# A change to a kernel

A Trainium2 kernel in raw Bass for eight cores. Each change is traced through the code before it is run; then its result is given, and at the end why.

## The inputs

From the reference program:

~~~python
D_MODEL = 1024
BATCH = 4
SEQ = 8192
DEPTH = 1
HEAD_DIM = 64
A_Q_HEADS = 8
A_KV_HEADS = 2
A_HALF_WINDOW = 128
B_HEADS = 8
B_PATTERNS = ((128, 1), (512, 4), (2048, 16))
D_FF = 2816
ROPE_THETA = 10000.0
NORM_EPS = 1e-6
FFN_RES_WEIGHT = 0.5
A_Q_W = A_Q_HEADS * HEAD_DIM
A_KV_W = A_KV_HEADS * HEAD_DIM
B_W = B_HEADS * HEAD_DIM
IN_W = A_Q_W + 2 * A_KV_W + 3 * B_W
MIX_W = A_Q_W + B_W
def setup_inputs(seed: int = 0) -> dict:
    key = jax.random.key(seed)
    ks = jax.random.split(key, 16)
    f32 = jnp.float32
    nrm = lambda k, shape, scale: jax.random.normal(k, shape, f32) * scale
    gain = lambda k: 1.0 + 0.02 * jax.random.normal(k, (DEPTH, D_MODEL), f32)
    x = jax.random.normal(ks[0], (BATCH, SEQ, D_MODEL), f32)
    offsets = jax.random.randint(ks[1], (BATCH, 1), 0, 4096, dtype=jnp.int32)
    positions = (jnp.arange(SEQ, dtype=jnp.int32)[None, :] + offsets).astype(jnp.int32)
    return {
        "x": x,
        "positions": positions,
        "norm_ffn1": gain(ks[2]),
        "w_gate1": nrm(ks[3], (DEPTH, D_MODEL, D_FF), D_MODEL ** -0.5),
        "w_up1": nrm(ks[4], (DEPTH, D_MODEL, D_FF), D_MODEL ** -0.5),
        "w_down1": nrm(ks[5], (DEPTH, D_FF, D_MODEL), D_FF ** -0.5),
        "norm_mix": gain(ks[6]),
        "w_in": nrm(ks[7], (DEPTH, D_MODEL, IN_W), D_MODEL ** -0.5),
        "a_sink": nrm(ks[8], (DEPTH, A_Q_HEADS), 0.5),
        "w_out": nrm(ks[9], (DEPTH, MIX_W, D_MODEL), MIX_W ** -0.5),
        "norm_ffn2": gain(ks[10]),
        "w_gate2": nrm(ks[11], (DEPTH, D_MODEL, D_FF), D_MODEL ** -0.5),
        "w_up2": nrm(ks[12], (DEPTH, D_MODEL, D_FF), D_MODEL ** -0.5),
        "w_down2": nrm(ks[13], (DEPTH, D_FF, D_MODEL), D_FF ** -0.5),
        "norm_final": 1.0 + 0.02 * jax.random.normal(ks[14], (D_MODEL,), f32),
    }
~~~

## The kernel

This version passes the check below. Parts that the changes do not touch are left out, as marked.

~~~python
import contextlib
import math
import numpy as np
import concourse.bass as bass
import concourse.mybir as mybir
from concourse.bass_utils import run_bass_kernel_spmd
F32 = mybir.dt.float32
BF16 = mybir.dt.bfloat16
I32 = mybir.dt.int32
ALU = mybir.AluOpType
AF = mybir.ActivationFunctionType
P = 128
DM = 1024
DFF = 2816
NFC = 22
# ... lines 16 to 19 left out
LOC = 5120
TT = 512
EPS = 1e-6
INW = 2304
# ... lines 24 to 54 left out
def piece(kind, k, q, col, n, kn, blk, outs):
    return dict(kind=kind, k=k, q=q, col=col, n=n, kn=kn, blk=blk, outs=outs)
def batches_b(hf):
# ... lines 58 to 60 left out
    def d1(jj, col, left, right, kn=P):
# ... lines 62 to 65 left out
        if left and right:
            dims = [[q_at(ma + 8) - q_at(ma), 2], [32, 16], [1, 8]]
        else:
            dims = [[32, 16], [1, 8]]
# ... lines 70 to 75 left out
        t0 = -64 + 128 * j if kn == P else 0
        return piece("d1", (t0 - kt0, 1), (q_at(ma) - q_at(qm0), dims), col, n, kn, jj, outs)
    def d4(b, jj, col, left, right, kn=P):
# ... lines 79 to 81 left out
        k0 = 4 * (-64 + 128 * j) + b if kn == P else b
        qd = [[512, 2], [1, P]] if left and right else [[1, P]]
        od = [[32, 2], [P, 4], [1, 32]] if left and right else [[P, 4], [1, 32]]
        return piece("d4", (k0 - kt0, 4), (tl * 512 + b * P, qd), col, n, kn, 17 + 5 * b + jj, [(col, [[1, n]], b, tl * 32, od)])
    def d16(a, b, which, col, kn=P):
        r = 4 * a + b
        m0 = {"L": (64, 192)[hf], "R": (-64, 64)[hf]}[which]
        t0 = 16 * m0 + r if kn == P else r
        blk = 37 + 2 * r + (1 if which == "L" else 0)
        return piece("d16", (t0 - kt0, 16), (b * P + a * 32, [[512, 4], [1, 32]]), col, P, kn, blk, [(col, [[1, P]], b, a * P, [[1, P]])])
    def batch(pieces, kn, masks):
        res.append(dict(pieces=pieces, kn=kn, n=sum(p["n"] for p in pieces), masks=masks))
    for g in range(4):
        ps = [d1(4 * g + i + 1, 256 * i, 1, 1) for i in range(4 if g < 3 else 3)]
        masks = [(0, "LR1", [[0, len(ps)], [1, 256]])]
        if g == 3:
            ps.append(d1(16, 768, 1, 0))
            if hf:
                ps.append(d1(0, 896, 0, 1))
                masks = [(0, "LR1", [[0, 4], [1, 256]])]
            else:
                masks.append((768, "LR1", [[1, P]]))
        batch(ps, P, masks)
    if hf == 0:
        batch([d1(0, 0, 0, 1, 64)] + [d4(b, 0, P + P * b, 0, 1, 64) for b in range(4)], 64,
              [(0, "H1", [[1, P]]), (P, "H4", [[0, 4], [1, P]])])
    for b in range(4):
        ps = [d4(b, jj, 256 * (jj - 1), 1, 1) for jj in (1, 2, 3)] + [d4(b, 4, 768, 1, 0)]
        if hf:
            batch(ps + [d4(b, 0, 896, 0, 1)], P, [(0, "LR4", [[0, 4], [1, 256]])])
        else:
            batch(ps, P, [(0, "LR4", [[0, 3], [1, 256]]), (768, "LR4", [[1, P]])])
    rs = [(a, b) for b in range(4) for a in range(4)]
    if hf:
        for g in range(4):
            ps = []
            for i, (a, b) in enumerate(rs[4 * g:4 * g + 4]):
                ps += [d16(a, b, "L", 256 * i), d16(a, b, "R", 256 * i + P)]
            batch(ps, P, [(0, "LR16", [[0, 4], [1, 256]])])
    else:
        for g in range(2):
            batch([d16(a, b, "L", P * i) for i, (a, b) in enumerate(rs[8 * g:8 * g + 8])], P, [(0, "LR16", [[0, 8], [1, P]])])
        for g in range(2):
            batch([d16(a, b, "R", P * i, 64) for i, (a, b) in enumerate(rs[8 * g:8 * g + 8])], 64, [(0, "H16", [[0, 8], [1, P]])])
    return res
def batches_a(T):
    def pc(j, col, lo, hi):
        ni = hi - lo + 1
# ... lines 130 to 145 stand in the diff
    MASK_AT[_name] = NMASK
    NMASK += _n
def attention_table():
    supers = [dict(kind="B", hf=0, c=h // 2, odd=h % 2, ld=h // 2) for h in range(8)]
    supers += [dict(kind="A", hf=hf, c=c, odd=o, ld=4 + c) for c in range(4) for o in range(2) for hf in range(2)]
    supers += [dict(kind="B", hf=1, c=h // 2, odd=h % 2, ld=8 + h // 2) for h in range(8)]
    batches = []
    ld_end = {}
    for si, su in enumerate(supers):
        su["i"] = si
        if su["kind"] == "B":
# ... lines 157 to 172 left out
        su["end"] = len(batches)
        ld_end[su["ld"]] = len(batches)
    return supers, batches, ld_end
def build_program():
    nc = bass.Bass("TRN2", target_bir_lowering=False)
    def din(name, shape, dt=F32):
        return nc.dram_tensor(name, shape, dt, kind="ExternalInput")
# ... lines 180 to 183 left out
    mask_d = din("masks", [P, NMASK])
# ... lines 185 to 195 left out
    out_d = nc.dram_tensor("out", [OWN, DM], F32, kind="ExternalOutput")
    x1_d = nc.dram_tensor("x1s", [LOC, DM], F32, kind="Internal")
    qk_d = nc.dram_tensor("qks", [NCH, P, LOC], BF16, kind="Internal")
    v_d = nc.dram_tensor("vs", [LOC, VROW], BF16, kind="Internal")
    cat_d = nc.dram_tensor("cats", [32, P, 8, P], BF16, kind="Internal")
    cs_d = nc.dram_tensor("ropes", [3, 32, LOC], F32, kind="Internal")
    rt_d = nc.dram_tensor("rope_tables", [2, P, LOC], F32, kind="Internal")
    rden_d = nc.dram_tensor("rdens", [32, 2048], F32, kind="Internal")
    winb_d = nc.dram_tensor("w_in_b", [DM, INW], BF16, kind="Internal")
    woutb_d = nc.dram_tensor("w_out_b", [DM, DM], BF16, kind="Internal")
    wg2b_d = nc.dram_tensor("w_gate2_b", [DM, DFF], BF16, kind="Internal")
    wu2b_d = nc.dram_tensor("w_up2_b", [DM, DFF], BF16, kind="Internal")
    wd2b_d = nc.dram_tensor("w_down2_b", [DFF, DM], BF16, kind="Internal")
    SUPERS, BATCHES, LD_END = attention_table()
    with contextlib.ExitStack() as stack:
# ... lines 211 to 215 left out
        def A32(off, dims, p0=0, n=P):
            return bass.AP(big32, p0 * ROW32 + off // 4, [[ROW32, n]] + [list(d) for d in dims])
        def A16(off, dims, p0=0, n=P):
            return bass.AP(big16, p0 * ROW16 + off // 2, [[ROW16, n]] + [list(d) for d in dims])
        def AI(off, dims, p0=0, n=P):
            return bass.AP(bigi, p0 * ROW32 + off // 4, [[ROW32, n]] + [list(d) for d in dims])
        def PS32(bank, dims, off=0, p0=0, n=P):
            return bass.AP(ps32, p0 * 4096 + bank * 512 + off, [[4096, n]] + [list(d) for d in dims])
        def PS16(bank, dims, off=0, p0=0, n=P):
            return bass.AP(ps16, p0 * 8192 + bank * 1024 + off, [[8192, n]] + [list(d) for d in dims])
        def DR(t, off, dims):
            return bass.AP(t, off, [list(d) for d in dims])
        def sem(name):
            return stack.enter_context(nc.semaphore(name))
# ... lines 230 to 236 left out
        def ffn_layout(tag, arena, wdr, gain_k, src_d, dst_d, n_tiles, final, weights=None):
# ... lines 238 to 251 left out
            F.junk = arena.get(DM * 2)
            F.gain = arena.get(DM * 4)
            F.fgain = arena.get(DM * 4) if final else None
            F.end = arena.off
# ... lines 256 to 286 left out
        def pool_ffn_weights(e, F):
            for g in range(4):
                for (w_d, o_w) in ((F.wdr[0], F.wg), (F.wdr[1], F.wu)):
                    e.dma_start(out=A16(o_w + g * 704 * 2, [[DFF, NDC], [1, 704]]),
                                in_=DR(w_d, g * 704, [[DFF, P], [P * DFF, NDC], [1, 704]])).then_inc(F.s_w[g], 16)
            e.wait_ge(r_st, 48)
            for hf in range(2):
                e.dma_start(out=A16(F.wd + hf * 11 * DM * 2, [[DM, 11], [1, DM]]),
                            in_=DR(F.wdr[2], hf * 11 * P * DM, [[DM, P], [P * DM, 11], [1, DM]])).then_inc(F.s_wd, 16)
        def ffn_transposes(e, F, k):
# ... lines 297 to 299 left out
            for dc in range(NDC):
                ins = e.transpose(out=PS16(7, [[1, P]], off=dc * P), in_=A16(F.h[k % 2] + dc * P * 2, [[1, P]]),
                                  identity=ident)
            ins.then_inc(F.s_tr, 1)
        def ffn_stats(e, F, k):
# ... lines 305 to 308 left out
            e.activation(out=A16(F.h[k % 2], [[1, DM]]), in_=A32(F.xn[k % 2], [[1, DM]]), func=AF.Square, scale=1.0 / 32.0,
                         accum_out=ss).then_inc(F.s_sq, 1)
            e.wait_ge(F.s_sq, k + 1)
            e.activation(out=ss, in_=ss, func=AF.Sqrt, bias=EPS, scale=1.0).then_inc(F.s_rt, 1)
# ... lines 313 to 326 left out
        def ffn_load_gain(e, F):
            e.dma_start(out=A32(F.gain, [[1, DM]]), in_=DR(gains_d, F.gk * DM, [[0, P], [1, DM]])).then_inc(F.s_gain, 16)
            if F.final:
                e.dma_start(out=A32(F.fgain, [[1, DM]]), in_=DR(gains_d, 3 * DM, [[0, P], [1, DM]])).then_inc(F.s_gain, 16)
        def ffn_load_xn(e, F, k):
# ... lines 332 to 335 left out
            e.dma_start(out=A32(F.xn[k % 2], [[1, DM]]),
                        in_=DR(F.src, k * P * DM, [[DM, P], [1, DM]])).then_inc(F.s_xn[k % 2], 16)
        def pe_ffn(e, F, tail=None):
            for i in range(F.n):
                hT = F.hT[i % 2]
                e.wait_ge(F.s_hT, 4 * i + 4)
                for f in range(NFC):
# ... lines 343 to 348 left out
                    for dc in range(NDC):
                        ins = e.matmul(out=PS32(f % 2, [[1, TT]]), lhsT=A16(F.wg + (dc * DFF + f * P) * 2, [[1, P]]),
                                       rhs=A16(hT + dc * TT * 2, [[1, TT]]), start=(dc == 0), stop=(dc == NDC - 1))
                    ins.then_inc(F.s_g, 1)
                    if n >= 2:
                        e.wait_ge(F.s_a, n - 1)
                    for dc in range(NDC):
                        ins = e.matmul(out=PS32(2 + f % 2, [[1, TT]]), lhsT=A16(F.wu + (dc * DFF + f * P) * 2, [[1, P]]),
                                       rhs=A16(hT + dc * TT * 2, [[1, TT]]), start=(dc == 0), stop=(dc == NDC - 1))
                    ins.then_inc(F.s_u, 1)
# ... lines 359 to 364 left out
                for s in range(4):
                    for hf in range(2):
# ... lines 367 to 369 left out
                        for f in range(NFC):
                            ins = e.matmul(out=PS32(4 + m % 3, [[1, 512]]),
# ... lines 372 to 374 left out
                        ins.then_inc(F.s_d, 1)
                    if tail is not None and i == F.n - 1:
                        tail(s)
        def act_ffn(e, F):
            for i in range(F.n):
                for f in range(NFC):
# ... lines 381 to 384 left out
                    e.activation(out=A32(F.sg, [[1, TT]]), in_=PS32(f % 2, [[1, TT]]), func=AF.Silu).then_inc(F.s_sg, 1)
# ... lines 386 to 391 left out
                if F.final:
                    for s in range(4):
# ... lines 394 to 396 left out
                        e.activation(out=A16(F.junk, [[1, DM]]), in_=A32(F.xr[k % 2], [[1, DM]]), func=AF.Square,
                                     scale=1.0 / 32.0, accum_out=ss).then_inc(F.s_fsq, 1)
                        e.wait_ge(F.s_fsq, k + 1)
                        e.activation(out=ss, in_=ss, func=AF.Sqrt, bias=EPS, scale=1.0).then_inc(F.s_frt, 1)
        def dve_ffn(e, F, tail=None):
            for i in range(F.n):
                for f in range(NFC):
# ... lines 404 to 406 left out
                    e.tensor_tensor(out=A16(F.act + f * TT * 2, [[1, TT]]), in0=A32(F.sg, [[1, TT]]),
                                    in1=PS32(2 + f % 2, [[1, TT]]), op=ALU.mult).then_inc(F.s_a, 1)
# ... lines 409 to 411 left out
                for s in range(4):
# ... lines 413 to 415 left out
                    for hf in range(2):
                        m = 2 * k + hf
                        e.wait_ge(F.s_d, m + 1)
                        xh = A32(xr + hf * 2048, [[1, 512]])
# ... lines 420 to 443 left out
        def sp_ffn(e, F, tail=None, third=None):
            for i in range(F.n):
# ... lines 446 to 449 left out
                for s in range(4):
# ... lines 451 to 455 left out
                    e.dma_start(out=A32(F.xr[k % 2], [[1, DM]]),
                                in_=DR(F.src, k * P * DM, [[DM, P], [1, DM]])).then_inc(F.s_xr[k % 2], 16)
# ... lines 458 to 466 left out
        def dve_rope(e):
            cnt = [0]
            def step(ins):
                cnt[0] += 1
                ins.then_inc(r_ang, 1)
# ... lines 472 to 497 left out
        def act_rope(e):
            fl = lambda o: A32(o, [[1, RN]])
            e.wait_ge(r_ang, 9)
            e.activation(out=fl(R_SIN), in_=fl(R_U), func=AF.Sin, bias=0.0, scale=1.0).then_inc(r_sin, 1)
            e.activation(out=fl(R_NSIN), in_=fl(R_U), func=AF.Sin, bias=0.0, scale=-1.0).then_inc(r_sin, 1)
            e.wait_ge(r_ang, 16)
            e.activation(out=fl(R_COS), in_=fl(R_U), func=AF.Sin, bias=math.pi / 2, scale=1.0).then_inc(r_sin, 1)
# ... lines 505 to 507 left out
        def sp_rope_out(e):
            for i, (o, need) in enumerate(((R_COS, 3), (R_NSIN, 2), (R_SIN, 2))):
                e.wait_ge(r_sin, need)
                e.dma_start(out=DR(cs_d, i * 32 * LOC, [[RN, 4], [LOC, 32], [1, RN]]), in_=A32(o, [[1, RN]])).then_inc(r_st, 16)
        r_rep = sem("rope_spread")
        def sp_rope_spread(e):
            e.wait_ge(r_st, 48)
            for q in range(8):
                j, f = q // 2 % 2, q % 2
                for i, row in ((0, 16 * j), (1, (2 - f) * 32 + 16 * j)):
                    e.dma_start(out=DR(rt_d, (i * P + 16 * q) * LOC, [[LOC, 16], [1, LOC]]),
                                in_=DR(cs_d, row * LOC, [[LOC, 16], [1, LOC]])).then_inc(r_rep, 16)
# ... lines 520 to 527 left out
        pc = Arena(F1.end)
# ... lines 529 to 536 left out
        def pool_casts(e):
            def load(p):
                w, wb, cols, dc, c0, wd, g, s = PIECES[p]
                e.dma_start(out=A32(o_pcf, [[1, wd]]), in_=DR(w, dc * P * cols + c0, [[cols, P], [1, wd]])).then_inc(c_ld, 16)
            def during(i):
# ... lines 542 to 546 left out
                for j in range(NSLOT):
                    n = NSLOT * (i - 1) + j
                    e.wait_ge(F1.s_a, i * NFC + 2 * j + 1)
                    if n < len(PIECES):
# ... lines 551 to 559 left out
                        e.dma_start(out=DR(wb, dc * P * cols + c0, [[cols, P], [1, wd]]), in_=A16(o_pcb, [[1, wd]])).then_inc(s, 16)
                        if n + 1 < len(PIECES):
                            load(n + 1)
                    if n % 3 == 2:
                        w, wb, r, s = CASTS[n // 3]
                        e.dma_start(out=DR(wb, r * P * DM, [[DM, P], [1, DM]]),
                                    in_=DR(w, r * P * DM, [[DM, P], [1, DM]])).then_inc(s, 16)
# ... lines 567 to 625 left out
        def pe_p_transposes(e, k):
# ... lines 627 to 629 left out
            for dc in range(NDC):
                ins = e.transpose(out=PS16(7, [[1, P]], off=dc * P), in_=A16(o_hb[k % 2] + dc * P * 2, [[1, P]]),
                                  identity=ident)
            ins.then_inc(p_tr, 1)
        def pe_proj(e):
            e.wait_ge(p_win, 32)
            for T in range(NT1):
                hT = o_hT2[T % 2]
                e.wait_ge(p_hT, 4 * T + 4)
                for i, ch in enumerate(CHUNKS[T]):
# ... lines 640 to 642 left out
                    for dc in range(NDC):
                        ins = e.matmul(out=PS32(n % 4, [[1, TT]]), lhsT=A16(o_win + (dc * INW + ch * P) * 2, [[1, P]]),
                                       rhs=A16(hT + dc * TT * 2, [[1, TT]]), start=(dc == 0), stop=(dc == NDC - 1))
                    ins.then_inc(p_mm, 1)
                    if i in tr_at(T):
                        pe_p_transposes(e, 4 * (T + 1) + tr_at(T)[i])
                    if i in v_at(T):
# ... lines 650 to 653 left out
                        for dc in range(NDC):
                            ins = e.matmul(out=PS32(4 + v % 2, [[1, 512]]), lhsT=A16(hT + (dc * TT + s * P) * 2, [[1, P]]),
                                           rhs=A16(o_win + (dc * INW + NCH * P) * 2, [[1, 512]]),
                                           start=(dc == 0), stop=(dc == NDC - 1))
                        ins.then_inc(p_vm, 1)
                        if v < NVA:
                            if v:
                                e.wait_ge(p_va, v)
                            for dc in range(NDC):
                                ins = e.matmul(out=PS32(6, [[1, P]]), lhsT=A16(hT + (dc * TT + s * P) * 2, [[1, P]]),
                                               rhs=A16(o_win + (dc * INW + NCH * P + 512) * 2, [[1, P]]),
                                               start=(dc == 0), stop=(dc == NDC - 1))
                            ins.then_inc(p_vam, 1)
        def act_proj(e):
            def stats(k):
# ... lines 669 to 672 left out
                e.activation(out=A16(o_hb[k % 2], [[1, DM]]), in_=A32(o_xa[k % 4], [[1, DM]]), func=AF.Square,
                             scale=1.0 / 32.0, accum_out=ss).then_inc(p_sq, 1)
                e.wait_ge(p_sq, k + 1)
                e.activation(out=ss, in_=ss, func=AF.Sqrt, bias=EPS, scale=1.0).then_inc(p_rt, 1)
            def norm(k):
                e.wait_ge(p_rc, k + 1)
                e.activation(out=A16(o_hb[k % 2], [[1, DM]]), in_=A32(o_xa[k % 4], [[1, DM]]), func=AF.Copy,
                             scale=A32(o_small + 4 * (64 + k), [[1, 1]])).then_inc(p_h, 1)
# ... lines 681 to 693 left out
            for hf in range(2):
                e.dma_start(out=A16(o_win + hf * 4 * INW * 2, [[INW, 4], [1, INW]]),
                            in_=DR(winb_d, hf * 4 * P * INW, [[INW, P], [P * INW, 4], [1, INW]])).then_inc(p_win, 16)
            e.wait_ge(r_rep, 16 * 16)
            for i, o in enumerate((o_cosT, o_sinT)):
                e.dma_start(out=A32(o, [[1, 2 * TT]]), in_=DR(rt_d, i * P * LOC, [[LOC, P], [1, 2 * TT]])).then_inc(p_tab, 16)
# ... lines 700 to 704 left out
            for i, o in enumerate((o_cosT, o_sinT)):
                e.dma_start(out=A32(o + 2 * TT * 4, [[1, LOC - 2 * TT]]),
                            in_=DR(rt_d, i * P * LOC + 2 * TT, [[LOC, P], [1, LOC - 2 * TT]])).then_inc(p_tab2, 16)
            for T in range(NT1):
                for i in range(len(CHUNKS[T])):
                    if i in tr_at(T):
                        ready(4 * (T + 1) + tr_at(T)[i])
                    if i in v_at(T):
# ... lines 713 to 719 left out
                        e.copy(out=A16(row, [[65, 8], [1, 64]]), in_=PS32(4 + v % 2, [[64, 8], [1, 64]])).then_inc(p_v, 1)
                        if v < NVA:
                            e.wait_ge(p_vam, v + 1)
                            e.copy(out=A16(row + VW * 2, [[65, 2], [1, 64]]), in_=PS32(6, [[64, 2], [1, 64]])).then_inc(p_va, 1)
# ... lines 724 to 732 left out
        def dve_proj(e):
            dve_p_recip(e, 5)
            e.wait_ge(p_tab, 32)
            for T in range(NT1):
                if T == 2:
                    e.wait_ge(p_tab2, 32)
                for i, ch in enumerate(CHUNKS[T]):
# ... lines 740 to 747 left out
                    e.tensor_tensor(out=A32(o_tR[n % 2], [[1, TT]]), in0=PS32(n % 4, [[1, TT]]),
                                    in1=A32(o_sinT + T * TT * 4, [[1, TT]]), op=ALU.mult).then_inc(p_raw, 1)
                    e.tensor_tensor(out=A32(o_tC[n % NR], [[1, TT]]), in0=PS32(n % 4, [[1, TT]]),
# ... lines 751 to 753 left out
        def pool_proj(e):
            seq = [(T, ch) for T in range(NT1) for ch in CHUNKS[T]]
            e.wait_ge(p_mm, 1)
            for sl in range(NV):
                e.memset(A16(o_vrow[sl] + 64 * 2, [[65, 10], [1, 1]]), 1.0).then_inc(p_one, 1)
# ... lines 759 to 779 left out
        def sp_xa(e, k):
# ... lines 781 to 784 left out
            e.dma_start(out=A32(o_xa[k % 4], [[1, DM]]),
                        in_=DR(x1_d, k * P * DM, [[DM, P], [1, DM]])).then_inc(p_xa[k % 4], 16)
# ... lines 787 to 790 left out
        def sp_proj(e):
            seq = [(T, ch) for T in range(NT1) for ch in CHUNKS[T]]
            def store(n):
                T, ch = seq[n]
                e.wait_ge(p_add, n + 1)
                e.dma_start(out=DR(qk_d, ch * P * LOC + T * TT, [[LOC, P], [1, TT]]),
# ... lines 797 to 801 left out
            for T in range(NT1):
                for i in range(len(CHUNKS[T])):
# ... lines 804 to 810 left out
                    if i in v_at(T):
# ... lines 812 to 816 left out
                        e.dma_start(out=DR(v_d, v * P * VROW, [[VROW, P], [1, w]]),
                                    in_=A16(o_vrow[v % NV], [[1, w]])).then_inc(p_st[v % NV], 16)
            store(NCHK - 1)
        def proj_done(e):
            for sl in range(NV):
                e.wait_ge(p_st[sl], 16 * len(range(sl, NSUB1, NV)))
            for sl in range(NG):
                e.wait_ge(p_qs[sl], 16 * len(range(sl, NCHK, NG)))
# ... lines 825 to 844 left out
        assert aa.off >= F1.end
# ... lines 846 to 856 left out
        a_sink_s = sem("a_sink")
        a_es = sem("a_exp_sink")
        a_ld = [sem("a_qk_load%d" % i) for i in range(2)]
        a_lkA = sem("a_kA_load")
        a_lv1 = sem("a_vB_d1")
# ... lines 862 to 867 stand in the diff
        a_O = sem("a_pv")
        a_ev = [sem("a_out_copied%d" % b) for b in range(4)]
        ACT_BANKS = (1, 3)
        DVE_BANKS = (0, 2)
        a_rdl = sem("a_den_load")
# ... lines 873 to 877 left out
        NSUP = len(SUPERS)
        NBAT = len(BATCHES)
        LDS = [("B", 0, c) for c in range(4)] + [("A", 0, c) for c in range(4)] + [("B", 1, c) for c in range(4)]
# ... lines 881 to 883 left out
        def load_qk(e, ld):
            kind, hf, c = LDS[ld]
            sl = ld % 2
            ch = c if kind == "A" else 5 + c
            q0, nq = (0, OWN) if kind == "A" else (2048 * hf, 2048)
            e.dma_start(out=A16(o_QE[sl], [[1, nq]], p0=0, n=64),
                        in_=DR(qk_d, ch * P * LOC + q0, [[LOC, 64], [1, nq]])).then_inc(a_ld[sl], 16)
            e.dma_start(out=A16(o_QO[sl], [[1, nq]], p0=64, n=64),
                        in_=DR(qk_d, (ch * P + 64) * LOC + q0, [[LOC, 64], [1, nq]])).then_inc(a_ld[sl], 16)
            if kind == "B":
                k0, nk = (1024, 4096) if hf else (0, 3072)
                e.dma_start(out=A16(o_K[sl], [[1, nk]]),
                            in_=DR(qk_d, (9 + c) * P * LOC + k0, [[LOC, P], [1, nk]])).then_inc(a_ld[sl], 16)
        def vblocks(e, blk, nblk, blk_step, tok, tok_step, blk_tok, s, n=P):
            e.dma_start(out=A16(v_at_block(blk), [[blk_step * VW, nblk], [1, VW]], n=n),
                        in_=DR(v_d, tok * VROW, [[tok_step * VROW, n], [blk_tok * VROW, nblk], [1, VW]])).then_inc(s, 16)
# ... lines 900 to 927 stand in the diff
                su = bt["su"]
                sl = su["ld"] % 2
                if i == 0 or BATCHES[i - 1]["su"]["ld"] != su["ld"]:
                    e.wait_ge(a_ld[sl], LD_CNT[su["ld"]])
                    if su["kind"] == "A":
# ... lines 933 to 935 left out
                qb = o_QO[sl] if su["odd"] else o_QE[sl]
                kb = o_kA if su["kind"] == "A" else o_K[sl]
                for p in bt["pieces"]:
                    ins = e.matmul(out=PS32(2 * (i % 2), [[1, p["n"]]], off=p["col"], n=p["kn"]),
                                   lhsT=A16(kb + p["k"][0] * 2, [[p["k"][1], p["kn"]]]),
                                   rhs=A16(qb + p["q"][0] * 2, p["q"][1]), start=True, stop=True, skip_group_check=True)
                ins.then_inc(a_S, 1)
            def values(i):
                bt = BATCHES[i]
                su = bt["su"]
                isB = su["kind"] == "B"
# ... lines 947 to 955 stand in the diff
                for p, (col, cdims, bank, off, dims) in outs:
                    b = bank if isB else bt["tl"]
                    fresh = bt["first"] and b not in touched
                    if fresh:
                        touched.add(b)
                        if su["i"]:
                            e.wait_ge(a_ev[b], su["i"])
                    lhsT = (A16(v_at_block(p["blk"]) + h * 130, [[1, 65]], n=p["kn"]) if isB else
                            A16(o_vA + (p["blk"] * 130 + su["odd"] * 65) * 2, [[1, 65]], n=p["kn"]))
                    ins = e.matmul(out=PS32(4 + b, dims, off=off, n=65), lhsT=lhsT,
                                   rhs=A16(o_pT[i % NPT] + col * 2, cdims, n=p["kn"]),
                                   start=fresh, stop=False, skip_group_check=True)
                ins.then_inc(a_O, 1)
# ... lines 969 to 980 left out
        def copy_out(e, bt, b):
            su = bt["su"]
            out = A32(o_HB[su["i"] % NHB] + b * 2048, [[1, 512]], n=65)
            src = PS32(4 + b, [[1, 512]], n=65)
            if su["kind"] == "B":
                return e.copy(out=out, in_=src) if b in ACT_BANKS else e.tensor_copy(out, src)
            es = A32(o_es + 4 * (su["c"] + 4 * su["odd"]), [[1, 1]], n=65)
            if b in ACT_BANKS:
                return e.activation(out=out, in_=src, func=AF.Identity, bias=es, scale=1.0)
            return e.tensor_scalar(out=out, in0=src, scalar1=es, scalar2=None, op0=ALU.add)
        def act_attn(e):
            def evac(i):
# ... lines 993 to 995 left out
                if set(bt["ends"]) & set(ACT_BANKS):
                    e.wait_ge(a_O, i + 1)
# ... lines 998 to 1002 left out
            for i, bt in enumerate(BATCHES):
                e.wait_ge(a_S, i + 1)
                if i >= NPT:
                    e.wait_ge(a_O, i - NPT + 1)
                e.activation(out=A16(o_pT[i % NPT], [[1, bt["n"]]], n=bt["kn"]),
                             in_=PS32(2 * (i % 2), [[1, bt["n"]]], n=bt["kn"]), func=AF.Exp, scale=0.125).then_inc(a_E, 1)
# ... lines 1009 to 1019 left out
        def dve_attn(e):
            def evac(i):
# ... lines 1022 to 1024 left out
                if set(bt["ends"]) & set(DVE_BANKS):
                    e.wait_ge(a_O, i + 1)
# ... lines 1027 to 1031 left out
            def normalize(s):
                su = SUPERS[s]
# ... lines 1034 to 1036 left out
                if su["kind"] == "B":
                    dims, out = [[1, 2048]], [[1, 2048]]
                else:
                    dims, out = [[512, 4], [32, 16], [1, 32]], [[32, 4], [P, 16], [1, 32]]
                e.tensor_tensor(out=A16(o_CT[s % 2], out, n=64), in0=A32(o_HB[s % NHB], dims, n=64),
                                in1=A32(o_RB[s % 2], dims, n=64), op=ALU.mult).then_inc(a_cm, 1)
# ... lines 1043 to 1049 left out
            for su in SUPERS:
                due[su["end"] + 5] = su["i"]
                late[su["end"] + 12] = su["i"]
            for i in range(NBAT + 13):
                if i < NBAT:
                    bt = BATCHES[i]
# ... lines 1056 to 1062 stand in the diff
                if 1 <= i <= NBAT and BATCHES[i - 1]["ends"]:
                    if BATCHES[i - 1]["su"]["i"] == 8 and BATCHES[i - 1]["tl"] == 0:
                        e.wait_ge(a_es, 1)
                    evac(i - 1)
                if i in due:
                    recip(due[i])
                if i in late:
# ... lines 1070 to 1075 stand in the diff
                            in_=A16(o_CT[s % 2], [[P, 16], [1, P]], n=64)).then_inc(a_cs[s % 2], 16)
        def sp_attn_first(e):
            for sl in range(NV):
                e.wait_ge(p_st[sl], 16 * len(range(sl, 17, NV)))
            load_v(e, 0, ("d1",))
            for sl in range(NG):
                e.wait_ge(p_qs[sl], 16 * len(range(sl, CHUNK0[5] + 10, NG)))
            for sl in range(2):
                e.wait_ge(F1.s_st[sl], 16 * 2 * F1.n)
            e.wait_ge(a_zq, 2)
            load_qk(e, 0)
        def sp_attn(e):
# ... lines 1088 to 1090 left out
            load_v(e, 0, ("d4", "d16"))
            e.wait_ge(a_zq, 4)
            load_qk(e, 1)
            e.dma_start(out=A16(o_kA, [[1, 33 * P]]), in_=DR(qk_d, 4 * P * LOC, [[LOC, P], [1, 33 * P]])).then_inc(a_lkA, 16)
            e.dma_start(out=A16(o_vA, [[130, 33], [1, 130]]),
                        in_=DR(v_d, VW, [[VROW, P], [P * VROW, 33], [1, 130]])).then_inc(a_lvA, 16)
            for s, su in enumerate(SUPERS):
# ... lines 1098 to 1101 left out
                if su["end"] == LD_END[su["ld"]] and su["ld"] + 2 < len(LDS):
                    e.wait_ge(a_O, su["end"])
                    load_qk(e, su["ld"] + 2)
                e.wait_ge(a_rd, s + 1)
                e.dma_start(out=DR(rden_d, s * 2048, [[16, P], [1, 16]]), in_=A32(o_RD[s % 2], [[1, 16]])).then_inc(a_rst, 16)
                e.wait_ge(a_rst, 16 * (s + 1))
                if s >= 2:
# ... lines 1109 to 1116 stand in the diff
                                in_=DR(woutb_d, 0, [[DM, P], [P * DM, NDC], [1, DM]])).then_inc(o_wo_s, 16)
        def attn_done(e):
            for sl in range(2):
                e.wait_ge(a_cs[sl], 16 * (NSUP // 2))
        ar = Arena(F1.wg)
        g_wg = ar.get(NDC * DFF * 2)
        g_act = ar.get(NFC * TT * 2)
        g_sg = ar.get(TT * 4)
        assert ar.off <= o_wo
        ar = Arena(o_wo + NDC * DM * 2)
        g_wu = ar.get(NDC * DFF * 2)
        g_wd = ar.get(NFC * DM * 2)
        g_hT = ar.get(NDC * TT * 2)
        g_xn = [ar.get(DM * 4) for _ in range(2)]
        g_xr = [ar.get(DM * 4) for _ in range(2)]
# ... lines 1132 to 1137 stand in the diff
        o_mm = sem("o_proj")
        o_r = sem("o_resid")
        o_st = [sem("o_store%d" % i) for i in range(2)]
        g_s_w = [sem("g_gate_up_w%d" % g) for g in range(4)]
        g_s_wd = sem("g_down_w")
        g_s_gain = sem("g_final_gain")
        g_s_sq = sem("g_sumsq")
        g_s_rt = sem("g_root")
        g_s_rc = sem("g_recip")
        g_s_h = sem("g_h")
# ... lines 1148 to 1158 left out
        g_s_frc = sem("g_fin_recip")
        g_s_fo = sem("g_fin_out")
        g_s_st = [sem("g_store%d" % i) for i in range(2)]
        def rows(t_d, k):
            hf, b, a = k // 16, k // 4 % 4, k % 4
            return DR(t_d, (2048 * hf + 4 * a + b) * DM, [[16 * DM, P], [1, DM]])
        def pe_last(e):
            def oproj(k):
                e.wait_ge(o_cl, 16 * (k + 1))
                for hh in range(2):
                    m = 2 * k + hh
# ... lines 1170 to 1176 stand in the diff
                e.wait_ge(g_s_h, k + 1)
                if k:
                    e.wait_ge(g_s_hT, k)
                for dc in range(NDC):
                    ins = e.transpose(out=PS16(7, [[1, P]], off=dc * P), in_=A16(g_h + dc * P * 2, [[1, P]]), identity=ident)
                ins.then_inc(g_s_tr, 1)
# ... lines 1183 to 1188 left out
            for i in range(NT2):
                e.wait_ge(g_s_hT, 4 * i + 4)
                e.wait_ge(o_r, 8 * (i + 1))
                for f in range(NFC):
# ... lines 1193 to 1198 left out
                    for dc in range(NDC):
                        ins = e.matmul(out=PS32(f % 2, [[1, TT]]), lhsT=A16(g_wg + (dc * DFF + f * P) * 2, [[1, P]]),
                                       rhs=A16(g_hT + dc * TT * 2, [[1, TT]]), start=(dc == 0), stop=(dc == NDC - 1))
                    ins.then_inc(g_s_g, 1)
                    if n >= 2:
                        e.wait_ge(g_s_a, n - 1)
                    for dc in range(NDC):
                        ins = e.matmul(out=PS32(2 + f % 2, [[1, TT]]), lhsT=A16(g_wu + (dc * DFF + f * P) * 2, [[1, P]]),
                                       rhs=A16(g_hT + dc * TT * 2, [[1, TT]]), start=(dc == 0), stop=(dc == NDC - 1))
                    ins.then_inc(g_s_u, 1)
# ... lines 1209 to 1211 left out
                for s in range(4):
# ... lines 1213 to 1216 left out
                    for hf in range(2):
# ... lines 1218 to 1220 left out
                        for f in range(NFC):
                            ins = e.matmul(out=PS32(4 + m % 3, [[1, 512]]), lhsT=A16(g_act + (f * TT + s * P) * 2, [[1, P]]),
                                           rhs=A16(g_wd + (f * DM + hf * 512) * 2, [[1, 512]]), start=(f == 0), stop=(f == NFC - 1))
                        ins.then_inc(g_s_d, 1)
                if i + 1 < NT2:
                    transposes(4 * (i + 1) + 3)
        def act_last(e):
            junk = A16(g_sg, [[1, DM]])
# ... lines 1229 to 1235 stand in the diff
            def norm(k):
# ... lines 1237 to 1243 stand in the diff
                e.copy(out=A16(g_hT + (k % 4) * P * 2, [[TT, NDC], [1, P]]),
                       in_=PS16(7, [[P, NDC], [1, P]])).then_inc(g_s_hT, 1)
            e.wait_ge(c_gu, 16 * 64)
            gate_up_weights(e, 0)
            for s in range(4):
# ... lines 1249 to 1253 left out
            for i in range(NT2):
                for f in range(NFC):
# ... lines 1256 to 1259 left out
                    e.activation(out=A32(g_sg, [[1, TT]]), in_=PS32(f % 2, [[1, TT]]), func=AF.Silu).then_inc(g_s_sg, 1)
                e.wait_ge(g_s_a, (i + 1) * NFC)
                for s in range(4):
# ... lines 1263 to 1270 left out
                    e.activation(out=junk, in_=A32(g_xr[k % 2], [[1, DM]]), func=AF.Square, scale=1.0 / 32.0,
                                 accum_out=ss).then_inc(g_s_fsq, 1)
                    e.wait_ge(g_s_fsq, k + 1)
                    e.activation(out=ss, in_=ss, func=AF.Sqrt, bias=EPS, scale=1.0).then_inc(g_s_frt, 1)
                if i + 1 < NT2:
                    evac(4 * i + 7)
        def dve_last(e):
            def add(k):
                e.wait_ge(o_xl[k % 2], 16 * (k // 2 + 1))
# ... lines 1280 to 1293 stand in the diff
                    e.wait_ge(g_s_sg, n + 1)
                    e.wait_ge(g_s_u, n + 1)
                    e.tensor_tensor(out=A16(g_act + f * TT * 2, [[1, TT]]), in0=A32(g_sg, [[1, TT]]),
                                    in1=PS32(2 + f % 2, [[1, TT]]), op=ALU.mult).then_inc(g_s_a, 1)
                for s in range(4):
# ... lines 1299 to 1303 left out
                    for hf in range(2):
                        m = 2 * k + hf
                        e.wait_ge(g_s_d, m + 1)
                        xh = A32(xr + hf * 2048, [[1, 512]])
                        e.scalar_tensor_tensor(out=xh, in0=PS32(4 + m % 3, [[1, 512]]), scalar=0.5, in1=xh,
                                               op0=ALU.mult, op1=ALU.add).then_inc(g_s_r, 1)
                    ss = A32(o_small + 4 * (128 + k), [[1, 1]])
                    xa = A32(xr, [[1, DM]])
# ... lines 1312 to 1323 stand in the diff
                if k + 4 < NSUB2:
                    store_x(k + 4)
                e.wait_ge(g_s_fo, k + 1)
                e.dma_start(out=rows(out_d, k), in_=A32(g_xr[k % 2], [[1, DM]])).then_inc(g_s_st[k % 2], 16)
        def gate_up_weights(e, g):
            for (w_d, o_w) in ((wg2b_d, g_wg), (wu2b_d, g_wu)):
                e.dma_start(out=A16(o_w + g * 704 * 2, [[DFF, NDC], [1, 704]]),
# ... lines 1331 to 1356 stand in the diff
            e.dma_start(out=A32(g_fgain, [[1, DM]]), in_=DR(gains_d, 3 * DM, [[0, P], [1, DM]])).then_inc(g_s_gain, 16)
            e.wait_ge(c_wd2, 16 * 22)
            for hf in range(2):
                e.dma_start(out=A16(g_wd + hf * 11 * DM * 2, [[DM, 11], [1, DM]]),
                            in_=DR(wd2b_d, hf * 11 * P * DM, [[DM, P], [P * DM, 11], [1, DM]])).then_inc(g_s_wd, 16)
            for i in range(NT2):
# ... lines 1363 to 1365 left out
                if more:
                    load_cat(4 * i + 4)
                    load_x(4 * i + 4)
                    load_x(4 * i + 5)
                for s in range(4):
                    if more and s < 3:
                        load_cat(4 * i + 5 + s)
                    if more and s < 2:
                        load_x(4 * i + 6 + s)
# ... lines 1375 to 1418 left out
        def _(e):
# ... lines 1420 to 1430 left out
            for sl in range(2):
                e.wait_ge(g_s_st[sl], 16 * (NSUB2 // 2))
    return nc
def _masks():
# ... lines 1435 to 1443 left out
        return (c[None, :] <= k).astype(np.float32)
    def H(c):
        m = np.zeros((P, P), np.float32)
        m[0:64] = R(c)[64:128]
        return m
# ... lines 1449 to 1455 stand in the diff
    cols = []
    for c in range(4):
        cols += [c * 64 + d, (c + 4) * 64 + d]
    cols += [512 + d, 576 + d]
    cols += [768 + h * 64 + d for h in range(8)]
# ... lines 1461 to 1463 left out
def _w_out_order():
    rows = []
    for c in range(4):
        rows += [np.arange(c * 64, c * 64 + 64), np.arange((c + 4) * 64, (c + 4) * 64 + 64)]
    return np.concatenate(rows + [np.arange(512, 1024)])
# ... lines 1469 to 1473 left out
def make_in_maps(inputs):
# ... lines 1475 to 1481 left out
    masks = _masks()
    common = {
        "invf": invf, "ident": ident, "masks": masks, "gains": np.ascontiguousarray(gains),
# ... lines 1485 to 1496 left out
    for c in range(8):
        b, hf = c // 2, c % 2
# ... lines 1499 to 1504 left out
        m = dict(common)
# ... lines 1506 to 1515 left out
        b, hf = c // 2, c % 2
# ... lines 1517 to 1522 left out
~~~

## The check

Each version is built for the chip and then run in the instruction-level simulator with its race detector on. The run must end, and the outputs must be finite and agree with the reference within bounds. A version can fail by a data race, a semaphore race, a deadlock, NaN or inf, wrong values, a read of memory that it has not written, or a refusal by the build. The simulator fills memory that was never written with NaN and refuses most reads of bytes that still belong to an earlier tile.

## Change 1, to the kernel above

~~~diff
--- before.py
+++ after.py
@@ -130,16 +130,16 @@
         return piece("a", (P * (4 * T + j), 1), (T * 512 + 8 * lo, [[8, ni], [32, 16], [1, 8]]), col, P * ni, P, 4 * T + j,
                      [(col, [[1, P * ni]], 0, 8 * lo, [[8, ni], [32, 16], [1, 8]])])
     if T:
-        one = [pc(1, 0, 0, 2), pc(-1, 384, 0, 0), pc(2, 512, 1, 3), pc(4, 896, 3, 3)]
-        name = "A0"
+        one = [pc(-1, 0, 0, 0), pc(1, 128, 0, 2), pc(2, 512, 1, 3), pc(4, 896, 3, 3)]
+        m1 = (0, "A0", [[384, 3], [1, 256]])
     else:
         one = [pc(1, 0, 0, 2), pc(4, 384, 3, 3), pc(2, 512, 1, 3)]
-        name = "A1"
+        m1 = (0, "A1", [[1, 896]])
     two = [pc(0, 0, 0, 1), pc(3, 256, 2, 3)]
     n1 = sum(p["n"] for p in one)
-    return [dict(pieces=one, kn=P, n=n1, masks=[(0, name, [[1, n1]])]),
-            dict(pieces=two, kn=P, n=512, masks=[(0, "A2", [[1, 512]])])]
-MASKS = (("LR1", 256), ("LR4", 256), ("LR16", 256), ("H1", 128), ("H4", 128), ("H16", 128), ("A0", 1024), ("A1", 896), ("A2", 512))
+    return [dict(pieces=one, kn=P, n=n1, masks=[m1]),
+            dict(pieces=two, kn=P, n=512, masks=[(128, "A2", [[1, 256]])])]
+MASKS = (("LR1", 256), ("LR4", 256), ("LR16", 256), ("H1", 128), ("H4", 128), ("H16", 128), ("A0", 1024), ("A1", 896), ("A2", 256))
 MASK_AT = {}
 NMASK = 0
 for _name, _n in MASKS:
@@ -862,6 +862,9 @@
         a_lv4 = sem("a_vB_d4")
         a_lv16 = sem("a_vB_d16")
         a_lvA = sem("a_vA_load")
+        a_lw1 = sem("a_vB_d1_second")
+        a_lw4 = sem("a_vB_d4_second")
+        a_lw16 = sem("a_vB_d16_second")
         a_S = sem("a_scores")
         a_E = sem("a_exp")
         a_M = sem("a_masked")
@@ -900,28 +903,35 @@
         def load_v(e, hf, kinds, part=None):
             if "d1" in kinds:
                 if hf:
-                    vblocks(e, 0, 17, 1, 1984, 1, 128, a_lv1)
+                    vblocks(e, 0, 9, 1, 1984, 1, 128, a_lw1)
+                    vblocks(e, 9, 8, 1, 1984 + 9 * 128, 1, 128, a_lw1)
                 else:
                     vblocks(e, 1, 16, 1, 64, 1, 128, a_lv1)
                     vblocks(e, 0, 1, 1, 0, 1, 128, a_lv1, n=64)
             if "d4" in kinds:
                 for b in range(4) if part is None else (part,):
                     if hf:
-                        vblocks(e, 17 + 5 * b, 5, 1, 1792 + b, 4, 512, a_lv4)
+                        vblocks(e, 17 + 5 * b, 5, 1, 1792 + b, 4, 512, a_lw4)
                     else:
                         vblocks(e, 17 + 5 * b + 1, 4, 1, 256 + b, 4, 512, a_lv4)
                 if not hf:
                     vblocks(e, 17, 4, 5, 0, 4, 1, a_lv4, n=64)
             if "d16" in kinds:
                 if part in (None, 0):
-                    vblocks(e, 38, 16, 2, 3072 if hf else 1024, 16, 1, a_lv16)
+                    if hf:
+                        vblocks(e, 38, 8, 2, 3072, 16, 1, a_lw16)
+                        vblocks(e, 54, 8, 2, 3080, 16, 1, a_lw16)
+                    else:
+                        vblocks(e, 38, 16, 2, 1024, 16, 1, a_lv16)
                 if part in (None, 1):
                     if hf:
-                        vblocks(e, 37, 16, 2, 1024, 16, 1, a_lv16)
+                        vblocks(e, 37, 8, 2, 1024, 16, 1, a_lw16)
+                        vblocks(e, 53, 8, 2, 1032, 16, 1, a_lw16)
                     else:
                         vblocks(e, 37, 16, 2, 0, 16, 1, a_lv16, n=64)
         V_SECOND = {8: ("d1", None), 9: ("d4", 0), 10: ("d4", 1), 11: ("d4", 2), 12: ("d4", 3), 13: ("d16", 0), 14: ("d16", 1)}
-        V_CNT = {0: {"d1": 32, "d4": 80, "d16": 32}, 1: {"d1": 48, "d4": 144, "d16": 64}}
+        V_CNT = {0: {"d1": (a_lv1, 32), "d4": (a_lv4, 80), "d16": (a_lv16, 32)},
+                 1: {"d1": (a_lw1, 32), "d4": (a_lw4, 64), "d16": (a_lw16, 64)}}
         def pe_attn(e):
             def scores(i):
                 bt = BATCHES[i]
@@ -947,9 +957,10 @@
                 h = 2 * su["c"] + su["odd"]
                 e.wait_ge(a_M, i + 1)
                 if su["i"] in (0, 24):
-                    for kind, s in (("d1", a_lv1), ("d4", a_lv4), ("d16", a_lv16)):
+                    for kind in ("d1", "d4", "d16"):
                         if any(p["kind"] == kind for p in bt["pieces"]):
-                            e.wait_ge(s, V_CNT[su["hf"]][kind])
+                            s, n = V_CNT[su["hf"]][kind]
+                            e.wait_ge(s, n)
                 elif bt["first"] and su["i"] == 8:
                     e.wait_ge(a_lvA, 16)
                 outs = [(p, o) for p in bt["pieces"] for o in p["outs"]]
@@ -1056,7 +1067,7 @@
                     e.wait_ge(a_E, i + 1)
                     for mi, (col, name, dims) in enumerate(bt["masks"]):
                         n0 = dims[-1][1]
-                        pd = [[n0, dims[0][1]], [1, n0]] if len(dims) == 2 else dims
+                        pd = [[n0, dims[0][1]], [1, n0]] if dims[0][0] == 0 else dims
                         pa = A16(o_pT[i % NPT] + col * 2, pd, n=bt["kn"])
                         ins = e.tensor_tensor(out=pa, in0=pa, in1=A16(o_msk + MASK_AT[name] * 2, dims, n=bt["kn"]), op=ALU.mult)
                     ins.then_inc(a_M, 1)
@@ -1070,6 +1081,10 @@
                     normalize(late[i])
         def pool_attn(e):
             for s, su in enumerate(SUPERS):
+                if s == 8:
+                    e.wait_ge(a_O, SUPERS[7]["end"])
+                if s in V_SECOND:
+                    load_v(e, 1, (V_SECOND[s][0],), V_SECOND[s][1])
                 ch = su["c"] + (0 if su["kind"] == "A" else 4)
                 e.wait_ge(a_cm, s + 1)
                 e.dma_start(out=DR(cat_d, (su["hf"] * 16 * P + 64 * su["odd"]) * 1024 + ch * P, [[1024, 64], [P * 1024, 16], [1, P]]),
@@ -1109,8 +1124,6 @@
                     e.wait_ge(a_cm, s - 1)
                 e.dma_start(out=A32(o_RB[s % 2], [[1, 2048]], n=64),
                             in_=DR(rden_d, s * 2048, [[0, 64], [1, 2048]])).then_inc(a_rb, 16)
-                if s in V_SECOND:
-                    load_v(e, 1, V_SECOND[s][0], V_SECOND[s][1])
                 if s == 25:
                     e.wait_ge(c_wout, 16 * 8)
                     e.dma_start(out=A16(o_wo, [[DM, NDC], [1, DM]]),
@@ -1132,6 +1145,10 @@
         g_h = ar.get(DM * 2)
         g_cat = ar.get(DM * 2)
         g_fgain = ar.get(DM * 4)
+        def g_cat_at(k):
+            return g_act + k * DM * 2 if k < 4 else g_cat
+        def g_x_at(k):
+            return g_act + 4 * DM * 2 + (k - 2) * DM * 4 if k in (2, 3) else g_xn[k % 2]
         o_wo_s = sem("o_wout")
         o_cl = sem("o_cat_load")
         o_xl = [sem("o_x_load%d" % i) for i in range(2)]
@@ -1170,7 +1187,7 @@
                     if m >= 4:
                         e.wait_ge(o_r, m - 3)
                     for cc in range(NDC):
-                        ins = e.matmul(out=PS32(m % 4, [[1, 512]]), lhsT=A16(g_cat + cc * P * 2, [[1, P]]),
+                        ins = e.matmul(out=PS32(m % 4, [[1, 512]]), lhsT=A16(g_cat_at(k) + cc * P * 2, [[1, P]]),
                                        rhs=A16(o_wo + (cc * DM + hh * 512) * 2, [[1, 512]]), start=(cc == 0), stop=(cc == NDC - 1))
                     ins.then_inc(o_mm, 1)
             def transposes(k):
@@ -1229,7 +1246,7 @@
             def stats(k):
                 ss = A32(o_small + 4 * k, [[1, 1]])
                 e.wait_ge(o_r, 2 * k + 2)
-                e.activation(out=junk, in_=A32(g_xn[k % 2], [[1, DM]]), func=AF.Square, scale=1.0 / 32.0,
+                e.activation(out=junk, in_=A32(g_x_at(k), [[1, DM]]), func=AF.Square, scale=1.0 / 32.0,
                              accum_out=ss).then_inc(g_s_sq, 1)
                 e.wait_ge(g_s_sq, k + 1)
                 e.activation(out=ss, in_=ss, func=AF.Sqrt, bias=EPS, scale=1.0).then_inc(g_s_rt, 1)
@@ -1237,7 +1254,7 @@
                 e.wait_ge(g_s_rc, k + 1)
                 if k:
                     e.wait_ge(g_s_tr, k)
-                e.activation(out=A16(g_h, [[1, DM]]), in_=A32(g_xn[k % 2], [[1, DM]]), func=AF.Copy,
+                e.activation(out=A16(g_h, [[1, DM]]), in_=A32(g_x_at(k), [[1, DM]]), func=AF.Copy,
                              scale=A32(o_small + 4 * k, [[1, 1]])).then_inc(g_s_h, 1)
             def evac(k):
                 e.wait_ge(g_s_tr, k + 1)
@@ -1280,14 +1297,15 @@
                 for hh in range(2):
                     m = 2 * k + hh
                     e.wait_ge(o_mm, m + 1)
-                    xh = A32(g_xn[k % 2] + hh * 2048, [[1, 512]])
+                    xh = A32(g_x_at(k) + hh * 2048, [[1, 512]])
                     e.tensor_tensor(out=xh, in0=PS32(m % 4, [[1, 512]]), in1=xh, op=ALU.add).then_inc(o_r, 1)
                 ss = A32(o_small + 4 * k, [[1, 1]])
                 e.wait_ge(g_s_rt, k + 1)
                 e.reciprocal(out=ss, in_=ss).then_inc(g_s_rc, 1)
             for s in range(4):
                 add(s)
-            e.wait_ge(g_s_gain, 16)
+            for sl in range(2):
+                e.wait_ge(o_st[sl], 32)
             for i in range(NT2):
                 for f in range(NFC):
                     n = i * NFC + f
@@ -1312,12 +1330,14 @@
                     e.wait_ge(g_s_frt, k + 1)
                     e.reciprocal(out=ss, in_=ss).then_inc(g_s_frc, 1)
                     e.wait_ge(g_s_frc, k + 1)
+                    if k == 0:
+                        e.wait_ge(g_s_gain, 16)
                     e.scalar_tensor_tensor(out=xa, in0=xa, scalar=ss, in1=A32(g_fgain, [[1, DM]]), op0=ALU.mult,
                                            op1=ALU.mult).then_inc(g_s_fo, 1)
         def pool_last(e):
             def store_x(k):
                 e.wait_ge(o_r, 2 * k + 2)
-                e.dma_start(out=rows(x1_d, k), in_=A32(g_xn[k % 2], [[1, DM]])).then_inc(o_st[k % 2], 16)
+                e.dma_start(out=rows(x1_d, k), in_=A32(g_x_at(k), [[1, DM]])).then_inc(o_st[k % 2], 16)
             for s in range(4):
                 store_x(s)
             for k in range(NSUB2):
@@ -1331,26 +1351,22 @@
                             in_=DR(w_d, g * 704, [[DFF, P], [P * DFF, NDC], [1, 704]])).then_inc(g_s_w[g], 16)
         def sp_last(e):
             def load_cat(k):
-                if k:
+                if k > 4:
                     e.wait_ge(o_mm, 2 * k)
-                e.dma_start(out=A16(g_cat, [[1, DM]]), in_=DR(cat_d, k * P * 1024, [[1024, P], [1, 1024]])).then_inc(o_cl, 16)
+                e.dma_start(out=A16(g_cat_at(k), [[1, DM]]), in_=DR(cat_d, k * P * 1024, [[1024, P], [1, 1024]])).then_inc(o_cl, 16)
             def load_x(k):
-                if k >= 2:
+                if k >= 4:
                     e.wait_ge(o_st[k % 2], 16 * (k // 2))
                     e.wait_ge(g_s_h, k - 1)
-                e.dma_start(out=A32(g_xn[k % 2], [[1, DM]]), in_=rows(x1_d, k)).then_inc(o_xl[k % 2], 16)
+                e.dma_start(out=A32(g_x_at(k), [[1, DM]]), in_=rows(x1_d, k)).then_inc(o_xl[k % 2], 16)
             def load_xr(k):
                 e.wait_ge(o_st[k % 2], 16 * (k // 2 + 1))
                 if k >= 2:
                     e.wait_ge(g_s_st[k % 2], 16 * (k // 2))
                 e.dma_start(out=A32(g_xr[k % 2], [[1, DM]]), in_=rows(x1_d, k)).then_inc(g_s_xr[k % 2], 16)
-            load_cat(0)
-            load_x(0)
-            load_x(1)
-            for k in range(1, 4):
+            for k in range(4):
                 load_cat(k)
-                if k < 3:
-                    load_x(k + 1)
+                load_x(k)
             e.wait_ge(c_gu, 16 * 64)
             for g in range(1, 4):
                 gate_up_weights(e, g)
@@ -1449,7 +1465,7 @@
     M = np.ones((P, P), np.float32)
     l, r = L(c1), R(c1)
     parts = {"LR1": [l, r], "LR4": [L(c4), R(c4)], "LR16": [L(nat), R(nat)], "H1": [H(c1)], "H4": [H(c4)], "H16": [H(nat)],
-             "A0": [l, M, r, r, l, M, r, l], "A1": [l, M, r, l, l, M, r], "A2": [M, r, l, M]}
+             "A0": [r, l, M, r, l, M, r, l], "A1": [l, M, r, l, l, M, r], "A2": [r, l]}
     return np.ascontiguousarray(np.concatenate([np.concatenate(parts[n], 1) for n, _ in MASKS], 1))
 def _w_in_order():
     d = np.concatenate([np.arange(0, 16), np.arange(32, 48), np.arange(16, 32), np.arange(48, 64)])
~~~

### Trace

1. Hunks in order.
- `batches_a`: pieces reordered for T>0, masks narrowed, A2 shrunk to 256.
- New semaphores `a_lw1`, `a_lw4`, `a_lw16`.
- `load_v`: the hf=1 d1 and d16 loads are split, and all hf=1 loads use the new semaphores; `V_CNT` now holds pairs.
- `values`: unpacks the pair.
- `dve_attn`: the test that builds `pd`.
- `pool_attn`: gains the second V loads; `sp_attn` loses them.
- `g_cat_at` and `g_x_at`: cat 0..3 and x 2..3 now live inside `g_act`. Readers in PE, ACT, DVE and Pool are renamed.
- `dve_last`: `g_s_gain` wait moved; `o_st` waits added.
- `sp_last`: waits of `load_cat` and `load_x` loosened; the opening loop becomes four cats and four x.
- `_masks`: new A0 and A2.

2. Masks. For T>0 the columns are: j=-1 at 0..127, j=1 at 128..511, j=2 at 512..895, j=4 at 896..1023. No piece crosses column 512, so none crosses a PSUM bank. The old blocks were j=1: l,M,r; j=-1: r; j=2: l,M,r; j=4: l. The new A0 `[r, l, M, r, l, M, r, l]` matches the new order. `[[384, 3], [1, 256]]` covers blocks 0,1, then 3,4, then 6,7. Blocks 2 and 5 are M, all ones, so skipping them changes nothing. A2 was M,r,l,M; now columns 128..383 get r,l. A1 is unchanged.

3. Could `pd` go wrong? LR1 with `[[0, 4], [1, 256]]` has first step 0 and still gets `[[256, 4], [1, 256]]`. A0 has first step 384, so `pd` equals `dims`. `[[1, 896]]` and `[[1, P]]` pass through. Data and mask advance alike. Widths follow `MASKS`, so `MASK_AT` stays consistent; the lines that load the masks are left out.

4. Second V loads.
- d1: blocks 0..8 from token 1984 and 9..16 from 1984+1152, two DMAs, 32.
- d4: four DMAs, 64.
- d16: blocks 38..52 from 3072, 54..68 from 3080, 37..51 from 1024 and 53..67 from 1032, four DMAs, 64.

All three counts match `V_CNT[1]`. The first-half counts are 2, 5 and 2 DMAs: 32, 80, 32, also matching. Each wait is for the full total of its own semaphore, so sharing among those DMAs is harmless.

5. Does Pool overwrite V blocks still being read? `e.wait_ge(a_O, SUPERS[7]["end"])` at s=8 comes after every hf=0 B read. That is a matmul increment, and the Trainium skill's TensorE page states that matmuls complete in program order. Whether all `v_d` stores precede the loads rests partly on lines that are left out; the chain would run through SP, the first V loads, PE and `a_O`. There is no cycle: stores for s≤7 are issued before the wait, and super 7's batches need only earlier stores. `load_v` receives a one-element tuple, so membership works.

6. Space inside `g_act`: 22*512*2 = 22528 bytes. Cats use 0..8191, x 2 uses 8192..12287 and x 3 uses 12288..16383. Both fit without overlap. `g_act` lies below `o_wo`; its attention-time occupants must be finished when SP starts. `attn_done` would give that, but its call site is left out.

7. Does DVE's first `g_act` write come too early? `add(3)` waits `o_mm` 8, so PE has read cats 0..3. `o_st[sl] >= 32` covers stores 0,2 and 1,3; store 4 needs `o_r` 10, and the visible order puts its add later. ACT's read in `norm(3)` precedes transpose 3, hT 4, the first gate matmul and the first `g_s_sg`, which DVE awaits. These reads are closed.

8. The loosened `load_cat`. Before, `if k:` waited `o_mm >= 2*k`, so load 1 was issued only after `oproj(0)` had consumed load 0; one cat DMA at a time counted on `o_cl`. Now the loop `for k in range(4)` issues cats 0,1,2,3 with no wait, since the wait applies only for `k > 4`. All four do `.then_inc(o_cl, 16)`. PE still does `e.wait_ge(o_cl, 16 * (k + 1))`.

9. Run it with k=0. PE needs `o_cl >= 16`. Cat 0 gives up to 16 single completions, and cats 1..3 another 48, all possibly in flight. With ten parts of cat 0 and six of cat 1 landed, the value is 16 and PE reads an incomplete `g_cat_at(0)`. The Trainium skill's DMA page says exactly this of two in-flight DMAs sharing one semaphore, and says that completion is not FIFO per issuing engine. So being on the one SP queue does not order them. The same applies at 32 and 48; 64 is the total of the first four, but cat 4 also has no wait of its own against them.

10. Is the same true of x? `load_x` waits only for `k >= 4`. Loads 0 and 2 both increment `o_xl[0]`, and 1 and 3 `o_xl[1]`. `add(0)` does `e.wait_ge(o_xl[k % 2], 16 * (k // 2 + 1))`, that is 16, which load 2 alone can satisfy. Previously load 2 waited on `o_st[0] >= 16`, after add 0 and its store, so the two could not overlap. A second instance of the fault.

11. Does another wait separate them? Between the four iterations SP executes only `load_cat(k)` and `load_x(k)`, neither of which waits for k<4. PE's own waits before `oproj(0)` on `o_wo_s`, if any, concern other increments. Nothing printed closes it.

12. Remaining places. `load_x(4)` waits `o_st[0] >= 32` and `g_s_h >= 3`, so x 0 is stored and normalised before `g_xn[0]` is reused. Cat 4 goes into a fresh `g_cat`; cat 5 waits `o_mm >= 10`. The `g_s_gain` wait at k=0 still precedes the first read of `g_fgain`.

13. Weighing. Masks, V loads and the aliasing in `g_act` appear sound. The concurrent loads on `o_cl` and `o_xl` let a wait be met by increments of the wrong DMA, structurally and on every run. The unordered read of the cat bytes is a consequence, so a data race report is the second candidate. The forecast is a semaphore race, at `o_cl` or `o_xl`.

Verdict before the run: it fails with a semaphore race (chance of passing: 9 in 100).

### Result

The version failed with a semaphore race.

~~~text
SemaphoreRace: PE (I-13015) waits for semaphore $198 o_cat_load >= 16, which can be met by SP (I-28546) (incremented it to 16) and also by SP (I-28550) (incremented it to 48): on hardware the wait may pass after either.
~~~

## Trying a fix

Steps 8 and 9 found it: PE's `o_cat_load >= 16` can be met by SP's I-28546 (16) or I-28550 (48). Concurrent destinations need separate semaphores, `o_xl` (step 10) too. Stores 0 and 2 now also overlap, so `load_xr(0)` must wait for both, 32; likewise `load_xr(1)`.

~~~diff
--- before.py
+++ after.py
@@ -1151,6 +1151,6 @@
             return g_act + 4 * DM * 2 + (k - 2) * DM * 4 if k in (2, 3) else g_xn[k % 2]
         o_wo_s = sem("o_wout")
-        o_cl = sem("o_cat_load")
-        o_xl = [sem("o_x_load%d" % i) for i in range(2)]
+        o_cl = [sem("o_cat_load%d" % i) for i in range(5)]
+        o_xl = [sem("o_x_load%d" % i) for i in range(4)]
         o_mm = sem("o_proj")
         o_r = sem("o_resid")
@@ -1182,5 +1182,5 @@
         def pe_last(e):
             def oproj(k):
-                e.wait_ge(o_cl, 16 * (k + 1))
+                e.wait_ge(o_cl[min(k, 4)], 16 * max(k - 3, 1))
                 for hh in range(2):
                     m = 2 * k + hh
@@ -1294,5 +1294,5 @@
         def dve_last(e):
             def add(k):
-                e.wait_ge(o_xl[k % 2], 16 * (k // 2 + 1))
+                e.wait_ge(o_xl[k if k < 4 else k % 2], 16 * (k // 2 if k >= 4 else 1))
                 for hh in range(2):
                     m = 2 * k + hh
@@ -1354,12 +1354,12 @@
                 if k > 4:
                     e.wait_ge(o_mm, 2 * k)
-                e.dma_start(out=A16(g_cat_at(k), [[1, DM]]), in_=DR(cat_d, k * P * 1024, [[1024, P], [1, 1024]])).then_inc(o_cl, 16)
+                e.dma_start(out=A16(g_cat_at(k), [[1, DM]]), in_=DR(cat_d, k * P * 1024, [[1024, P], [1, 1024]])).then_inc(o_cl[min(k, 4)], 16)
             def load_x(k):
                 if k >= 4:
                     e.wait_ge(o_st[k % 2], 16 * (k // 2))
                     e.wait_ge(g_s_h, k - 1)
-                e.dma_start(out=A32(g_x_at(k), [[1, DM]]), in_=rows(x1_d, k)).then_inc(o_xl[k % 2], 16)
+                e.dma_start(out=A32(g_x_at(k), [[1, DM]]), in_=rows(x1_d, k)).then_inc(o_xl[k if k < 4 else k % 2], 16)
             def load_xr(k):
-                e.wait_ge(o_st[k % 2], 16 * (k // 2 + 1))
+                e.wait_ge(o_st[k % 2], 16 * max(k // 2 + 1, 2))
                 if k >= 2:
                     e.wait_ge(g_s_st[k % 2], 16 * (k // 2))
~~~

Cats 0 to 3 have one semaphore each, and cat 5 is issued only after PE consumed cat 4. X loads 4 and 5 reach 32 on the reused pair, after earlier adds. `load_xr` counts both opening stores, which need no later load. The risks are six more semaphores against the limit, a left-out user of the old names, or a hidden second fault in the V or mask changes. None of these appears likely. Chance of passing: 83 in 100.

The patched version passed the check.

The pass confirms that separate semaphores remove the reported race; the patched version was not run on a chip. It is a cure and keeps the unguarded loads of cats 0 to 3 and x 0 to 3. "Concurrent destinations need separate semaphores" is too strict: loads may share one semaphore where every wait counts the total of all that can be in flight, as the second V loads do. Here each cat and x load is awaited alone, so separate semaphores fit. No run tested the `o_xl` or `load_xr` hunk alone. "`load_xr(0)` must wait for both" is not shown: its call site is left out, and `load_x(4)`'s wait for 32 may come first. Separate semaphores for the early stores would spare `load_xr(0)` the wait for store 2.

## Why change 1 failed

The rule comes from the Trainium skill's DMA page: two DMAs in flight on one semaphore can fill each other's count, and completion is not FIFO per issuing engine. In the passing kernel `if k:` waited for `o_mm >= 2*k`, so cat 1 was issued only after `oproj(0)` had used cat 0. A chip would be exposed to a stale `g_cat_at(0)`; that page reports stale reads of this kind on trn2.

The trace in hindsight. Steps 8 and 9 decided it, and they hold: the message confirms them for `o_cat_load`.

Step 10's second instance, x 0 and 2 on `o_xl[0]`, is real by the code. The patched version removes it with four semaphores, and no run names it.

Step 12 does not examine `load_xr`. For k=0 and 1 its `o_st` wait of 16, taken alone, could be met by store 2 or 3, since `load_x(2)` and `load_x(3)` no longer wait for the earlier store. Its call sites are left out, so whether the waits of 32 in `load_x(4)` and `load_x(5)` come first cannot be read here. The patched version raises it to 32.

Steps 3, 5 and 6 leaned on left-out lines, about mask loading, `v_d` stores and the `attn_done` call site; the patched version leaves those places as they are and passes.

To carry over. When a change drops the wait between DMAs that share a counting semaphore, recheck every partial-count wait on it, and also on semaphores of later stages, such as stores, that the dropped wait had kept one at a time.
